# A change to a kernel

A Trainium2 kernel in Tile. Each change is traced through the code before it is run; then its result is given, and at the end why.

## The inputs

From the reference program:

~~~python
D_MODEL = 1024
BATCH = 1
SEQ = 256
DEPTH = 2
D_MIX = D_MODEL
HEAD_DIM = 64
RWKV_WIDTH = D_MIX // 2
RWKV_HEADS = RWKV_WIDTH // HEAD_DIM
MOBA_WIDTH = D_MIX - RWKV_WIDTH
MOBA_HEADS = MOBA_WIDTH // HEAD_DIM
DECAY_LORA = 64
ICLR_LORA = 64
GATE_LORA = 128
RWKV_PROJ = 3 * RWKV_WIDTH + DECAY_LORA + ICLR_LORA + GATE_LORA
MOBA_PROJ = 3 * MOBA_WIDTH
D_PROJ = RWKV_PROJ + MOBA_PROJ
LNX_EPS = 64e-5
MOBA_BLOCK = 256
MOBA_TOPK = 3
MOBA_Q_CHUNK = 16
REL_BUCKETS = 32
REL_MAX_DISTANCE = 1024
MEM_LEN = 256
XATTN_HEADS = 4
XATTN_HEAD_DIM = D_MODEL // XATTN_HEADS
D_FF = ((8 * D_MODEL // 3 + 127) // 128) * 128
FFN_RES_WEIGHT = 0.5
NORM_EPS = 1e-6
kernel_name = "hybrid_rwkv7_moba_macaron"
_drawn_inputs = setup_inputs
def setup_inputs(seed: int = 0) -> dict:
    key = jax.random.key(seed)
    ks = iter(jax.random.split(key, 40))
    f32 = jnp.float32
    def nrm(shape, scale):
        return scale * jax.random.normal(next(ks), shape, f32)
    def dense(fan_in, fan_out):
        return nrm((DEPTH, fan_in, fan_out), fan_in ** -0.5)
    def gain(n):
        return 1.0 + nrm((DEPTH, n), 0.02)
    W = RWKV_WIDTH
    return {
        "x": nrm((BATCH, SEQ, D_MODEL), 1.0),
        "mem": nrm((BATCH, MEM_LEN, D_MODEL), 1.0),
        "rel_bias": nrm((MOBA_HEADS, REL_BUCKETS), 0.5),
        "final_norm_g": 1.0 + nrm((D_MODEL,), 0.02),
        "ffn1_norm_g": gain(D_MODEL),
        "ffn1_w_in": dense(D_MODEL, 2 * D_FF),
        "ffn1_w_out": dense(D_FF, D_MODEL),
        "mix_norm_g": gain(D_MODEL),
        "w_mix_in": dense(D_MODEL, D_PROJ),
        "w_mix_out": dense(D_MIX, D_MODEL),
        "rwkv_mu": jax.random.uniform(next(ks), (DEPTH, RWKV_PROJ), f32),
        "rwkv_w0": jnp.linspace(-6.0, -1.0, W, dtype=f32)[None, :] + nrm((DEPTH, W), 0.1),
        "rwkv_w_up": nrm((DEPTH, DECAY_LORA, W), 0.5 * DECAY_LORA ** -0.5),
        "rwkv_a0": nrm((DEPTH, W), 0.1),
        "rwkv_a_up": dense(ICLR_LORA, W),
        "rwkv_g_up": dense(GATE_LORA, W),
        "rwkv_k_k": 0.85 + nrm((DEPTH, W), 0.02),
        "rwkv_k_a": 1.0 + nrm((DEPTH, W), 0.02),
        "rwkv_r_k": nrm((DEPTH, RWKV_HEADS, HEAD_DIM), 0.1),
        "rwkv_ln_g": gain(W),
        "rwkv_ln_b": nrm((DEPTH, W), 0.02),
        "xattn_norm_g": gain(D_MODEL),
        "mem_norm_g": gain(D_MODEL),
        "xattn_w_q": dense(D_MODEL, D_MODEL),
        "xattn_w_kv": dense(D_MODEL, 2 * D_MODEL),
        "xattn_w_o": dense(D_MODEL, D_MODEL),
        "ffn2_norm_g": gain(D_MODEL),
        "ffn2_w_in": dense(D_MODEL, 2 * D_FF),
        "ffn2_w_out": dense(D_FF, D_MODEL),
    }
def setup_inputs(seed=0):
    import zlib
    import numpy as np
    out = dict(_drawn_inputs(seed))
    spreads = {}
    factors = {'final_norm_g': 3.007,
     'ffn1_norm_g': 4.018,
     'rwkv_w_up': 2.992,
     'rwkv_a0': 2.693,
     'rwkv_k_k': 8.0,
     'rwkv_k_a': 4.998,
     'rwkv_ln_g': 5.605,
     'rwkv_ln_b': 5.243,
     'xattn_norm_g': 8.0,
     'mem_norm_g': 8.0,
     'ffn2_norm_g': 5.361}
    for name, (base, spread) in spreads.items():
        noise = np.random.default_rng([zlib.crc32(name.encode()), seed]).standard_normal(out[name].shape)
        drawn = base * np.exp(spread * noise) if base else spread * noise
        out[name] = jnp.asarray(drawn.astype(out[name].dtype))
    for name, factor in factors.items():
        out[name] = (out[name] * factor).astype(out[name].dtype)
    return out
~~~

## The kernel

This version passes the check below. Parts that the changes do not touch are left out, as marked.

~~~python
import math
from functools import partial
from itertools import islice
from contextlib import ExitStack, nullcontext
import concourse.bass as bass
import concourse.tile as tile
from concourse import mybir
FT = mybir.dt.float32
FR = mybir.dt.float32r
I32 = mybir.dt.int32
AF = mybir.ActivationFunctionType
OP = mybir.AluOpType
AX = mybir.AxisListType
D = 1024
S = 256
L = 2
DFF = 2816
NB = DFF // 256
KT = D // 128
CH = 64
NCH = S // CH
NORM_EPS = 1e-6
LNX_EPS = 64e-5
DECAY_C = math.exp(-0.5)
NEG = -1e30
XA, XBB, XY = 1.3, 0.0, 1.2
XI, XM, XC, XG = 1.0, 2.6, 1.2, 1.0
SQ = 3
AF_, AO = (7, 5), (3, 3)
HN, HM = 2, ("square", "scaled")
CU = {"b": 1, "ffn": 1, "out": 1, "tail": 2, "a": 2, "q": 2, "qk": 1, "v": 1, "w": 1}
RS = -0.5 * (3.0 / 8.0) ** 3
WB = 5
HEAP = {"e": 15, "xn": 4, "kv": 2, "sv": 2, "mo": 6, "ym": 2}
SMALL = {"k1": 6, "k2": 4, "k3": 2, "k4": 4, "n16": 4, "n8": 4, "n1": 6, "nr": 4}
BANKS = {"acc": 4, "tr": 2, "pm": 2}
G_FFN1, G_MIX, G_XA, G_MEM, G_FFN2 = 0, 8, 16, 24, 32
P_MU, P_W0, P_A0, P_KK, P_KA, P_RK, P_LNG, P_LNB = 40, 54, 58, 62, 66, 70, 74, 78
NPAR = 82
C_ID, C_MB, C_MK, C_BO, C_IND, C_SCAN, C_EYE, C_PAR = 0, 128, 256, 384, 512, 514, 770, 1026
NCON = 1028
def body(tc, ctx, I, out):
    nc = tc.nc
    cons = ctx.enter_context(tc.tile_pool(name="cons", bufs=1))
    wp = ctx.enter_context(tc.tile_pool(name="wp", bufs=1))
    hp = ctx.enter_context(tc.tile_pool(name="hp", bufs=1))
    sp = ctx.enter_context(tc.tile_pool(name="sp", bufs=1))
    ps = ctx.enter_context(tc.tile_pool(name="ps", bufs=1, space=bass.MemoryType.PSUM))
    dr = ctx.enter_context(tc.tile_pool(name="dr", bufs=1, space=bass.MemoryType.DRAM))
    V = nc.vector
    A = nc.scalar
    count = [0]
    loads = []
    marks, hold = {}, []
    def nm(p):
        count[0] += 1
        return f"{p}{count[0]}"
    def H(shape, dt=FT, name="h", tag="e"):
        return hp.tile(shape, dt, name=nm(name), tag=tag, bufs=HEAP[tag])
    def SM(shape, dt=FT, name="s", tag="sm"):
        return sp.tile(shape, dt, name=nm(name), tag=tag, bufs=SMALL.get(tag, 8))
    def BANK(tag):
        return ps.tile([128, 512], FT, name=nm(tag), tag=tag, bufs=BANKS[tag])
    def tt(out_, a, b, op):
        return V.tensor_tensor(out=out_, in0=a, in1=b, op=op)
    def stt(out_, a, s, b, op0, op1):
        V.scalar_tensor_tensor(out_, a, s, b, op0=op0, op1=op1)
    def copy(out_, in_, **k):
        return A.activation(out_, in_, AF.Copy, **k)
    def split(hi, lo, src):
        c = copy(hi, src)
        tt(lo, src, hi.bitcast(FT), OP.subtract)
        return c.ins
    def in_two(z):
        return z[:, 0:256], z[:, 256:512]
    def after(ins):
        return tc.issue_after(ins[0]) if ins else nullcontext()
    def mm(o, a, b, start=True, stop=True):
        nc.tensor.matmul(o, a, b, start=start, stop=stop, skip_group_check=True)
    def mm3(o, a, b, first, last):
        mm(o, a[0], b[0], first, False)
        mm(o, a[0], b[1], False, False)
        mm(o, a[1], b[0], False, last)
    def load(src, cuts, heap=False):
        raw = wp.tile([128, 2048], FT, name=nm("raw"), tag="raw", bufs=2)
        loads.append(nc.sync.dma_start(raw, src).ins)
        halves, pieces = [], []
        for i in range(2):
            if heap:
                hi, lo = (H([128, 1024], FR, "wb") for _ in range(2))
            else:
                hi, lo = (wp.tile([128, 1024], FR, name=nm(t), tag=t, bufs=WB) for t in ("whi", "wlo"))
# ... lines 93 to 98 left out
    def unit(src, cuts, heap=False, behind=()):
        halves, pieces = preload.pop() if preload else load(src, cuts, heap)
        with ExitStack() as st:
            if hold and hold.pop():
                for m in HM:
                    st.enter_context(tc.issue_after(marks[m]))
            for i, z in enumerate(pieces):
                with after(behind if 2 * i >= len(pieces) else []):
                    split(*z)
        return halves
    def rsqrt(v, n, tag):
        r = SM([128, n], name="rs", tag=tag)
        t = SM([128, n], name="rt", tag=tag)
        V.tensor_scalar(r.bitcast(I32), v.bitcast(I32), -0.5, float(0x5F3759DF), op0=OP.mult, op1=OP.add)
        def square():
            if n == 1:
                stt(t, r, v, r, OP.mult, OP.mult)
            else:
                tt(t, r, r, OP.mult)
                tt(t, t, v, OP.mult)
        square()
        stt(t, t, -10.0 / 3.0, t, OP.add, OP.mult)
        stt(r, t, 5.0, r, OP.add, OP.mult)
        square()
        stt(r, t, -3.0 * (8.0 / 3.0) ** 2, r, OP.add, OP.mult)
        return r
    x = [cons.tile([128, D], FT, name=f"x{t}") for t in range(2)]
    con = cons.tile([128, NCON], FT, name="con")
    par = cons.tile([128, L, NPAR], FT, name="par")
    nc.scalar.dma_start(par[:, 0, 0:8], I["params"][:, 0, 0:8])
    ident = con[:, C_ID:C_ID + 128]
    omu = cons.tile([128, L, 14], FT, name="omu")
    aux = cons.tile([128, L, 12], FT, name="aux")
    def constants(i):
        with tc.issue_after(loads[-1]):
            c = slice(128 + 225 * i, 353 + 225 * i)
            nc.sync.dma_start(con[:, c], I["consts"][:, c])
    def aux_params():
        with tc.issue_after(loads[-1]):
            nc.sync.dma_start(par[:, 0, 8:NPAR], I["params"][:, 0, 8:NPAR])
            nc.sync.dma_start(par[:, 1, :], I["params"][:, 1, :])
        V.tensor_scalar(omu, par[:, :, P_MU:P_MU + 14], -1.0, 1.0, op0=OP.mult, op1=OP.add)
        V.tensor_scalar(aux[:, :, 0:4], par[:, :, P_KK:P_KK + 4], -RS, None, op0=OP.mult)
        V.tensor_scalar(aux[:, :, 4:8], par[:, :, P_KA:P_KA + 4], -1.0, None, op0=OP.mult)
        V.tensor_scalar(aux[:, :, 8:12], par[:, :, P_LNG:P_LNG + 4], RS, None, op0=OP.mult)
    def norm_rows(xt):
        ss = SM([128, 2], name="ss", tag="n2")
        for n in range(2):
            junk = SM([128, 512], name="junk", tag="k2")
            marks["square"] = A.activation(junk, xt[:, n * 512:(n + 1) * 512], AF.Square, scale=1.0 / 32.0,
                                           accum_out=ss[:, n:n + 1]).ins
        v = SM([128, 1], name="v", tag="n1")
        V.tensor_scalar(v, ss[:, 0:1], ss[:, 1:2], NORM_EPS, op0=OP.add, op1=OP.add)
        return rsqrt(v, 1, "n1")
    def spread(rs):
        p = BANK("tr")
        for t, r in enumerate(rs):
            rb = SM([128, 128], name="rb", tag="k1")
            V.tensor_scalar(rb, r.to_broadcast([128, 128]), RS, None, op0=OP.mult)
            nc.tensor.transpose(p[:, t * 128:(t + 1) * 128], rb, ident)
        rT = H([128, S], name="rT", tag="mo")
        copy(rT, p[:, 0:S])
        return rT
    def norm_T(xt, t, put):
        r = norm_rows(xt)
        for n in range(2):
            xs = SM([128, 512], name="xs", tag="k2")
            marks["scaled"] = V.tensor_scalar(xs, xt[:, n * 512:(n + 1) * 512], r, RS, op0=OP.mult,
                                              op1=OP.mult).ins
            p = BANK("tr").rearrange("p (k t) -> p k t", k=4)
            for k in range(4):
                nc.tensor.transpose(p[:, k, :], xs[:, k * 128:(k + 1) * 128], ident)
            put(n, p)
    def XT(tag="xn"):
        return [H([128, 2, 2, S], FR, "xt", tag) for _ in range(4)]
    def tok(xT, k, t):
        return tuple(xT[k // 2][:, k % 2, i, t * 128:(t + 1) * 128] for i in range(2))
    def feat(xT, k):
        return tuple(xT[k // 2][:, k % 2, i, :] for i in range(2))
    def put_pair(xT, j, src):
        split(xT[j][:, :, 0, :], xT[j][:, :, 1, :], src)
    def normed(g):
        xT = []
        def do(t, pieces=()):
# ... lines 183 to 185 left out
            def put(n, p):
                for k in range(4):
                    kk = 4 * n + k
                    hi, lo = tok(xT, kk, t)
                    with after(last[-1:]):
                        c = copy(hi, p[:, k, :], scale=g[:, kk:kk + 1]).ins
                    stt(lo, p[:, k, :], g[:, kk:kk + 1], hi.bitcast(FT), OP.mult, OP.subtract)
                    if pieces:
                        with after([c]):
                            last.append(split(*pieces[kk]))
            norm_T(x[t], t, put)
            return last
        return xT, do
    def proj_b(xT, ws):
        ws = [tuple(a.rearrange("p (k n) -> p k n", k=2) for a in h) for h in ws]
        acc = []
        for t in range(2):
            acc.append(BANK("acc"))
            for k in range(KT):
                mm3(acc[t], tok(xT, k, t), tuple(a[:, k % 2, :] for a in ws[k // 2]),
                    k == 0, k == KT - 1)
            yield acc[t]
    ready = []
    def ahead(src, u):
        if u == 0:
            ready.clear()
        ready.extend(unit(src[u], CU["b"], True))
    def col_a(acc, xT, w):
        w = tuple(a.rearrange("p (k m) -> p k m", k=KT) for a in w)
        for k in range(KT):
            mm3(acc, tuple(a[:, k, :] for a in w), feat(xT, k), k == 0, k == KT - 1)
    def proj_a(xT, src, cuts):
        acc = BANK("acc").rearrange("p (c t) -> p c t", c=2)
        for c, w in enumerate(unit(src, cuts)):
            col_a(acc[:, c, :], xT, w)
        return acc
    def proj_out(lhs, src, nk, scale, post, following=None, split_tail=False):
        acc = [[BANK("acc") for _ in range(2)] for _ in range(2)]
        nu = nk // 2
        def do(w, k, t, n):
            mm3(acc[t][n], lhs(k, t), tuple(a[:, n * 512:(n + 1) * 512] for a in w),
                k == 0, k == nk - 1)
# ... lines 228 to 239 left out
        for t in range(2):
# ... lines 241 to 244 left out
            for n in range(2):
# ... lines 246 to 250 left out
                else:
                    tt(xs, acc[t][n], xs, OP.add)
            post(t)
            if t and following is not None:
                hold[:] = [1] * HN
            yield
    def run(gen):
        for _ in gen:
            pass
    def ffn(xT, w_in, w_out, post, following, early=None, first=None, scale=None):
        early = early or {}
        hT = [None] * (DFF // 256)
        def put_h(j, i, p):
            if hT[j] is None:
                hT[j] = H([128, 2, 2, S], FR, "hT")
            split(hT[j][:, i, 0, :], hT[j][:, i, 1, :], p)
        p = BANK("tr").rearrange("p (k t) -> p k t", k=2)
        for t, acc in enumerate(first or proj_b(xT, ready)):
            h = SM([128, 256], name="h", tag="k1")
            A.activation(h, acc[:, 0:256], AF.Silu, **({"scale": scale[0][t]} if scale else {}))
            tt(h, acc[:, 256:512], h, OP.mult)
            for k in range(2):
                nc.tensor.transpose(p[:, k, t * 128:(t + 1) * 128], h[:, k * 128:(k + 1) * 128], ident)
        hT[0] = H([128, 2, 2, S], FR, "hT")
        put_pair(hT, 0, p)
# ... lines 276 to 300 left out
        mems.extend(H([128, 4, S], name="memT", tag="sv") for _ in range(2))
# ... lines 302 to 323 left out
    def mem_load(l):
        if l == 0:
            return mems
        m = [H([128, 4, S], name="memT", tag="sv") for _ in range(2)]
        for n in range(2):
            nc.gpsimd.dma_start(m[n].rearrange("p c t -> p (c t)"), scr_mem[n])
        return m
    def mem_operand(m):
        mT = XT()
        for j in range(4):
            src = m[j // 2][:, 2 * (j % 2):2 * (j % 2) + 2, :]
            copy(mT[j][:, :, 0, :], src)
            marks["memory" if j else "first"] = tt(mT[j][:, :, 1, :], src, mT[j][:, :, 0, :].bitcast(FT), OP.subtract).ins
        return mT
    def xattn(l, xT, kTf, vx, post, following):
# ... lines 339 to 345 left out
        P_ = {}
        def scores(h):
            put_pair(qT, h, proj_a(xT, I["w_q"][l, h], CU["q"]))
            s = BANK("pm").rearrange("p (t m) -> p t m", t=2)
            for t in range(2):
                for k in range(2):
                    mm3(s[:, t, :], tok(qT, 2 * h + k, t), feat(kT, 2 * h + k), k == 0, k == 1)
            m = SM([128, 2], name="m", tag="n2")
            V.tensor_reduce(m, s, axis=AX.X, op=OP.max)
            V.tensor_scalar(m, m, -1.0 / 16.0, None, op0=OP.mult)
            e = SM([128, 2, S], name="e", tag="k2")
# ... lines 357 to 364 left out
        def mixv(h):
            e = P_[h]
            p = BANK("tr").rearrange("p (k t) -> p k t", k=2)
            for t in range(2):
                for k in range(2):
                    nc.tensor.transpose(p[:, k, t * 128:(t + 1) * 128],
                                        e[:, t, k * 128:(k + 1) * 128], ident)
            pT = tuple(SM([128, 2, S], FR, name="pT", tag="k2") for _ in range(2))
            split(pT[0], pT[1], p)
            o = BANK("pm").rearrange("p (c t) -> p c t", c=2)
            for c in range(2):
                for k in range(2):
# ... lines 377 to 382 left out
        for h in range(4):
            scores(h)
            if h:
                mixv(h - 1)
        og = proj_out(lambda k, t: tok(oT, k, t), I["w_o"][l], KT, None, post, following)
        next(og)
        mixv(3)
        run(og)
    scr_t = dr.tile([8, 384], FT, name="scr_t")
    scr_b = dr.tile([128, 8 * 384], FT, name="scr_b")
    table = []
    def bias_load():
        oh = SM([32, S], name="oh", tag="k2")
        rel = SM([32, 8], name="rel", tag="n16")
        table.extend((rel, oh))
        with tc.issue_after(loads[-1]):
            nc.sync.dma_start(oh, I["onehot"])
            nc.sync.dma_start(rel, I["rel_t"])
    def moba_bias():
        rel, oh = table
        u = SM([8, 384], name="u", tag="k2")
        V.memset(u[:, 256:384], NEG)
        p = BANK("pm")
        mm(p[0:8, 0:S], rel, oh)
        copy(u[:, 0:S], p[0:8, 0:S], scale=8.0)
        nc.gpsimd.dma_start(scr_t, u)
    def bias_copies(i):
        t = scr_t[:, :]
        with tc.issue_after(loads[-1]):
            nc.gpsimd.dma_start(scr_b[16 * i:16 * i + 16],
                                bass.AP(tensor=t.tensor, offset=t.offset, ap=[[0, 16], [1, 8 * 384]]))
    def moba(qT, kT, v, yT):
        scr = scr_b[:, :]
        cols = (slice(0, 128), slice(128, 384))
        probs, pTs = {}, {}
        def load_bias(p):
            if p < 4:
                bias[p] = SM([128, 2, S], name="bp", tag="k3")
                nc.gpsimd.dma_start(bias[p], bass.AP(
                    tensor=scr.tensor, offset=scr.offset + 2 * p * 384 + 127,
                    ap=[[8 * 384 - 1, 128], [384, 2], [1, S]]))
        bias = {}
        load_bias(0)
        yield 0.0
        def scores(p):
            load_bias(p + 1)
            s = [BANK("acc") for _ in range(2)]
            for t in range(2):
                for e in range(2):
                    r = half(e)
                    mm(s[e][:, cols[t]], qT[p // 2][r, p % 2, t * 128:(t + 1) * 128],
                       kT[p // 2][r, p % 2, 0:(t + 1) * 128])
            probs[p] = []
# ... lines 436 to 448 left out
        def turned(p):
            lg = probs.pop(p)
            q = [BANK("acc")[:, 0:384].rearrange("p (k t) -> p k t", k=3) for _ in range(2)]
            for e in range(2):
                for k in range(3):
                    nc.tensor.transpose(q[e][:, k, :], lg[e][:, k * 128:(k + 1) * 128], ident)
            pT = [SM([128, 3, 128], name="mpT", tag="k4") for _ in range(2)]
            for e in range(2):
                copy(pT[1 - e], q[1 - e])
            pTs[p] = pT
        def values(p):
            pT = pTs.pop(p)
            o = BANK("acc")
            for t in range(2):
                for k in range(t + 1):
                    for e in range(2):
                        h = 2 * p + e
                        mm(o[half(e), t * 128:(t + 1) * 128], v[k][:, h * 64:h * 64 + 64],
                           pT[e][:, t + k, :], k == 0, k == t)
            split(yT[0][:, p, :], yT[1][:, p, :], o[:, 0:S])
        scores(0)
        yield 1.0
        for p in range(4):
            if p < 3:
                scores(p + 1)
                yield 1.0
            turned(p)
            yield 0.7
            values(p)
            yield 1.0
    scr_mem = dr.tile([2, 128, D], FT, name="scr_mem")
    UA = cons.tile([128, 16, 32], FT, name="UA")
    nc.gpsimd.memset(UA, 0.0)
    def half(e):
        return slice(e * 64, e * 64 + 64)
    def rwkv(l, xT, yT):
        P = lambda c, p: par[:, l, c + p:c + p + 1]
        X = lambda c, p: aux[:, l, c + p:c + p + 1]
        f2 = lambda z: z.rearrange("p c t -> p (c t)")
        ch = lambda z: z.rearrange("p c (n t) -> p c n t", n=NCH)
        ups = H([128, 1024], name="ups")
        nc.gpsimd.dma_start(ups, I["ups"][l])
        def shifted(u, dst):
            acc = proj_a(xT, I["w_mixa"][l, u], CU["a"])
            for c in range(2):
                ct = 2 * u + c
                copy(dst[:, c, :], acc[:, c, :], scale=omu[:, l, ct:ct + 1])
                stt(dst[:, c, 1:S], acc[:, c, 0:S - 1], P(P_MU, ct), dst[:, c, 1:S], OP.mult, OP.add)
        wa = SM([128, 2, S], name="wa", tag="k2")
        shifted(0, wa)
        A.activation(wa[0:64, 0, :], wa[0:64, 0, :], AF.Tanh)
        A.activation(wa[:, 1, :], wa[:, 1, :], AF.Sigmoid)
        k, r, v = (H([128, 4, S], name="rkv") for _ in range(3))
        shifted(1, k[:, 0:2])
        sg, a, g, G1 = (H([128, 4, S], name=n) for n in ("sg", "a", "g", "G1"))
        low = [[BANK(tag).rearrange("p (c t) -> p c t", c=2) for _ in range(2)] for tag in ("pm", "tr")]
        for p in range(4):
            for which in range(2):
                rr = half(which)
                mm(low[p // 2][which][:, p % 2, :], ups[rr, p * 128:(p + 1) * 128], wa[rr, 0, :])
        for p in range(4):
            for which in range(2):
                A.activation((sg, a)[which][:, p, :], low[p // 2][which][:, p % 2, :], AF.Sigmoid,
                             bias=P((P_W0, P_A0)[which], p))
        for j in range(2):
            ac = BANK("acc").rearrange("p (c t) -> p c t", c=2)
            for c in range(2):
                p = 2 * j + c
                mm(ac[:, c, :], ups[:, 512 + p * 128:512 + (p + 1) * 128], wa[:, 1, :])
            for c in range(2):
                V.tensor_scalar(G1[:, 2 * j + c, :], ac[:, c, :], X(8, 2 * j + c), None, op0=OP.mult)
            copy(g[:, 2 * j:2 * j + 2, :], ac)
        shifted(2, k[:, 2:4])
        kk = H([128, 4, S], name="kk")
        sq = H([128, 4, S], name="sq")
        for p in range(4):
            V.tensor_scalar(kk[:, p, :], k[:, p, :], X(0, p), None, op0=OP.mult)
        A.activation(sq, kk, AF.Square, scale=1.0 / RS)
        Lc = H([128, 4, S], name="Lc")
        for p in range(4):
            V.tensor_tensor_scan(Lc[:, p, :], con[:, C_SCAN:C_SCAN + S], sg[:, p, :], 0.0,
                                 op0=OP.mult, op1=OP.add)
        G = H([128, 4, S], name="G")
        A.activation(G, Lc, AF.Exp, scale=-DECAY_C)
        Gi = H([128, 4, S], name="Gi")
        A.activation(Gi, Lc, AF.Exp, scale=DECAY_C)
        shifted(3, r[:, 0:2])
        pn = BANK("pm")
        for t in range(2):
            for p in range(4):
                mm(pn[:, t * 8 + 2 * p:t * 8 + 2 * p + 2], sq[:, p, t * 128:(t + 1) * 128],
                   con[:, C_IND:C_IND + 2])
        nv = SM([128, 16], name="nv", tag="n16")
        V.tensor_scalar(nv, pn[:, 0:16], 1e-24, None, op0=OP.max)
        rn = rsqrt(nv, 16, "n16")
        rb = H([128, 16, 64], name="rb")
        V.tensor_copy(rb, rn[:, :, None].to_broadcast([128, 16, 64]))
        km = H([128, 4, S], name="km")
        for p in range(4):
            A.activation(km[:, p, :], a[:, p, :], AF.Identity, bias=X(4, p), scale=P(P_KA, p))
        stt(f2(km), f2(km), 1.0, f2(k), OP.add, OP.mult)
        shifted(4, r[:, 2:4])
        for j in range(2):
            nb = BANK("tr").rearrange("p (c t) -> p c t", c=2)
            for c in range(2):
                for t in range(2):
                    s0 = t * 8 + 2 * (2 * j + c)
                    nc.tensor.transpose(nb[:, c, t * 128:(t + 1) * 128], rb[:, s0:s0 + 2, :], ident)
            tt(kk[:, 2 * j:2 * j + 2, :], nb, kk[:, 2 * j:2 * j + 2, :], OP.mult)
        stt(f2(a), f2(a), -1.0, f2(kk), OP.mult, OP.mult)
        shifted(5, v[:, 0:2])
        shifted(6, v[:, 2:4])
        pv = lambda z, cp: ch(z)[:, :, 2 * cp:2 * cp + 2, :].rearrange("p c n t -> p n c t")
        uc = lambda e: slice(e * 64, e * 64 + 64)
        dc = lambda e: slice((1 - e) * 64, (1 - e) * 64 + 64)
        BK = [H([128, 2, 4, 128], name="BK") for _ in range(2)]
        for cp in range(2):
            tt(BK[cp][:, :, :, 0:64], pv(a, cp), pv(Gi, cp), OP.mult)
            tt(BK[cp][:, :, :, 64:128], pv(km, cp), pv(Gi, cp), OP.mult)
        BV = km
        for p in range(4):
            stt(BV[:, p, :], r[:, p, :], P(P_RK, p), km[:, p, :], OP.mult, OP.mult)
        ZL = [[None, None] for _ in range(2)]
        for cp in range(2):
            two = lambda z: ch(z)[:, :, 2 * cp:2 * cp + 2, :]
            tt(two(kk)[:, :, :, 1:64], two(kk)[:, :, :, 1:64], two(G)[:, :, :, 0:63], OP.mult)
            tt(two(r), two(r), two(G), OP.mult)
            for e in range(2):
                hs = half(e)
                ZL[e][cp] = H([128, 2, 4, 128], name="ZL")
                copy(ZL[e][cp][hs, :, :, uc(e)], pv(kk, cp)[hs])
                copy(ZL[e][cp][hs, :, :, dc(e)], pv(r, cp)[hs])
        yield XA
        yield XBB
        XB = [H([128, 2, 4, 128], name="XB") for _ in range(2)]
        BT = [H([128, 2, 4, 128], name="BT") for _ in range(2)]
        quads = [slice(32 * b, 32 * b + 32) for b in range(4)]
        UD = SM([128, 16, 4, 4, 2], name="UD", tag="k2")
        for c in range(NCH):
            cp, cc = divmod(c, 2)
            pxs = [BANK(("pm", "tr")[cc]).rearrange("p (c t) -> p c t", c=4) for _ in range(2)]
            for p in range(4):
                for e in range(2):
                    hs = half(e)
                    for i in range(2):
                        mm(pxs[i][half(e ^ i), p, :], BK[cp][hs, cc, p, half(i)], ZL[e][cp][hs, cc, p, :])
            tt(XB[cp][:, cc], pxs[0], con[:, None, C_MB:C_MB + 128].to_broadcast([128, 4, 128]), OP.mult)
            for e in range(2):
                ho = half(1 - e)
                tt(ZL[e][cp][ho, cc], pxs[1][ho], con[ho, None, C_MK:C_MK + 128].to_broadcast([64, 4, 128]),
                   OP.mult)
            yield 2 * XY
            if cc:
                for b in range(4):
                    c0 = (b // 2) * 64 + (b % 2) * 32
                    z = XB[cp][quads[b], :, :, c0:c0 + 32]
                    copy(UD[quads[b], :, 2 * cp:2 * cp + 2].rearrange("p i n c b -> p (n c) b i"),
                         z.rearrange("p n c (b i) -> p (n c) b i", b=2))
                    r16 = slice(32 * b, 32 * b + 16)
                    nc.gpsimd.tensor_copy(UA[r16, cp * 8:cp * 8 + 8, 16:32],
                                          z[0:16, :, :, 16:32].rearrange("p n c t -> p (n c) t"))
        yield None
        UT = SM([128, 16, 2, 16], name="UT", tag="k2")
        V.transpose(UT.rearrange("p i b j -> p (i b j)"), UD.rearrange("p i n c b -> p (i n c b)"))
        both = SM([128, 512], name="both", tag="k2")
        ub, mb = (z.rearrange("p (a b) -> p a b", a=16) for z in in_two(both))
        ud, md = (z.rearrange("p (x r) -> p x r", x=2)[:, :, c:c + 128].rearrange(
            "p x (a b) -> p x a b", a=8)[:, :, :, c:c + 8] for z, c in ((both[:, 0:272], 0), (both[:, 240:512], 8)))
        par2 = [con[:, C_PAR + i:C_PAR + i + 1] for i in range(2)]
        ubT = ub.rearrange("p i j -> p j i")
        V.tensor_scalar(ubT, UT[:, :, 0, :], par2[0], None, op0=OP.mult)
        stt(ubT, UT[:, :, 1, :], par2[1], ubT, OP.mult, OP.add)
        nc.gpsimd.tensor_copy(mb, con[:, C_EYE:C_EYE + 256].rearrange("p (a b) -> p a b", a=16))
        for c in range(NCH):
            cp, cc = divmod(c, 2)
            pb = BANK(("tr", "pm")[cc]).rearrange("p (c t) -> p c t", c=4)
            for p in range(4):
                nc.tensor.transpose(pb[:, p, :], BK[cp][:, cc, p, :], ident)
            copy(BT[cp][:, cc, :, 0:64], pb[:, :, 0:64])
            for e in range(2):
                copy(BT[cp][half(1 - e), cc, :, 64:128], pb[half(e), :, 64:128])
        for i in range(6, -1, -1):
            n = 7 - i
            if n == 1:
                V.tensor_copy(md[:, :, 7, 6], ud[:, :, 6, 7])
                continue
            pr = SM([128, 2, n, n], name="pr", tag="k1")
            with after([marks["memory"]] if n == 2 else []):
                tt(pr, md[:, :, i + 1:8, i + 1:8],
                   ud[:, :, i, None, i + 1:8].to_broadcast([128, 2, n, n]), OP.mult)
            V.tensor_reduce(md[:, :, i + 1:8, i], pr, axis=AX.X, op=OP.add)
            yield 2 * XI
        lo, hi = slice(0, 8), slice(8, 16)
        pr = SM([128, 8, 8, 8], name="pr", tag="k2")
        um2 = SM([128, 8, 8], name="um2", tag="k1")
        tt(pr, mb[:, hi, None, hi].to_broadcast([128, 8, 8, 8]),
           ub[:, None, lo, hi].to_broadcast([128, 8, 8, 8]), OP.mult)
        V.tensor_reduce(um2, pr, axis=AX.X, op=OP.add)
        yield 2 * XI
        pr = SM([128, 8, 8, 8], name="pr", tag="k2")
        tt(pr, um2[:, :, None, :].to_broadcast([128, 8, 8, 8]),
           mb[:, lo, lo].rearrange("p l c -> p c l")[:, None, :, :].to_broadcast([128, 8, 8, 8]), OP.mult)
        V.tensor_reduce(mb[:, hi, lo], pr, axis=AX.X, op=OP.add)
        M, W2 = (SM([128, 16, 32], name=n, tag="k2") for n in ("M", "W2"))
        for z, zz in ((mb.rearrange("p a b -> p b a"), M), (mb, W2)):
            ex = SM([128, 16, 2, 16], name="ex", tag="k2")
            for b in range(2):
                V.tensor_scalar(ex[:, :, b, :], z, par2[b], None, op0=OP.mult)
            marks["inverse"] = V.transpose(zz.rearrange("p n (b i) -> p i n b", b=2), ex.rearrange("p i b j -> p (i b j)")).ins
        W = H([128, 16, 64], name="W")
        for e in range(2):
            nc.gpsimd.memset(W[e * 64 + 32:e * 64 + 64, :, 0:32], 0.0)
        SV = []
        pvt = []
        def values(c):
            if c >= NCH:
                return
            sv = H([128, 4, 2, 2, 64], name="SV", tag="sv")
            t, f = divmod(c, 2)
            if f == 0:
                pvt[:] = [BANK("tr").rearrange("p (c t) -> p c t", c=4)]
                for p in range(4):
                    nc.tensor.transpose(pvt[0][:, p, :], v[:, p, t * 128:(t + 1) * 128], ident)
            for e in range(2):
                copy(sv[half(1 - e), :, e, :, :],
                     pvt[0][half(f), :, None, e * 64:e * 64 + 64].to_broadcast([64, 4, 2, 64]))
            SV.append(sv)
        values(0)
        for e in range(2):
            nc.gpsimd.memset(SV[0][half(e), :, e, 0, :], 0.0)
        hq = [slice(e * 64, e * 64 + 32) for e in range(2)]
        hr = [slice(e * 64 + 32, e * 64 + 64) for e in range(2)]
        def inverse(cp):
            ix = slice(cp * 8, cp * 8 + 8)
            at = lambda i: cp * 8 + i
            T1, TB = (SM([128, 8, 32], name=n, tag="k1") for n in ("T1", "TB"))
            p1 = BANK("tr")[:, 0:256].rearrange("p (c t) -> p c t", c=8)
            for i in range(8):
                for q in quads:
                    mm(p1[q, i, :], UA[q, at(i), :], M[q, at(i), :])
            copy(T1, p1)
            yield XM
            p2, p3 = (z.rearrange("p (c t) -> p c t", c=8) for z in in_two(BANK("tr")))
            for i in range(8):
                for q in hq:
                    mm(p3[q, i, :], W2[q, at(i), :], T1[q, i, :])
            for q in hq:
                tt(M[q, ix, :], p3[q], M[q, ix, :], OP.add)
            yield XM / 2
            for i in range(8):
                for q in quads:
                    mm(p2[q, i, :], T1[q, i, :], W2[q, at(i), :])
            for z, c in ((hr, slice(32, 64)), (hq, slice(0, 32))):
                for q in z:
                    tt(W[q, ix, c], p2[q], W2[q, ix, :], OP.add)
            yield XM / 2
            p4 = BANK("tr")[:, 0:256].rearrange("p (c t) -> p c t", c=8)
            for i in range(8):
                for e in range(2):
                    mm(p4[hr[e], i, :], XB[cp][hq[e], i // 4, i % 4, e * 64 + 32:e * 64 + 64],
                       M[hq[e], at(i), :])
            for e in range(2):
                copy(TB[hr[e]], p4[hr[e]])
            yield XM
            p5 = BANK("tr")[:, 0:256].rearrange("p (c t) -> p c t", c=8)
            for i in range(8):
                for e in range(2):
                    mm(p5[hq[e], i, :], TB[hr[e], i, :], W[hr[e], at(i), 32:64])
            for e in range(2):
                copy(W[hq[e], ix, 32:64], p5[hq[e]])
# ... lines 719 to 722 left out
        for j in range(2):
            pb = BANK("pm").rearrange("p (c t) -> p c t", c=2)
            for c in range(2):
                mm(pb[:, c, :], con[:, C_BO:C_BO + 128], BV[:, 2 * j + c, :])
            tt(BV[:, 2 * j:2 * j + 2, :], pb, v[:, 2 * j:2 * j + 2, :], OP.mult)
        for p in range(4):
            stt(BV[:, p, :], BV[:, p, :], P(P_LNB, p), g[:, p, :], OP.add, OP.mult)
# ... lines 730 to 732 left out
        def chunk(c):
            cp, cc = divmod(c, 2)
            pz = BANK("pm").rearrange("p (c e t) -> p c e t", c=4, e=2)
            sv = SV[c]
            def from_state(part):
                for p in range(4):
                    for e in range(2):
                        o = half(e ^ part)
                        mm(pz[o, p, part, :], ZL[e][cp][:, cc, p, o], sv[:, p, e, 0, :], part == 0 and p == 0,
                           False)
            from_state(0)
            R = SM([128, 4, 64], name="R", tag="k1")
# ... lines 745 to 747 left out
            yield XC
            pa = BANK("pm").rearrange("p (s c t) -> p s c t", s=2, c=4)
            for p in range(4):
                for e in range(2):
                    mm(pa[half(e), 0, p, :], W[half(e), c * 4 + p, :], R[half(e), p, :])
            copy(sv[half(0), :, 0, 1, :], pa[half(0), 0])
            V.tensor_copy(sv[half(1), :, 1, 1, :], pa[half(1), 0])
            yield XC
            from_state(1)
            if c < NCH - 1:
                for p in range(4):
                    for e in range(2):
                        mm(pa[half(e), 1, p, :], BT[cp][:, cc, p, half(e)], sv[:, p, e, 1, :])
                ge = ch(G)[:, :, c, 63:64].to_broadcast([128, 4, 64])
                st = SM([128, 4, 64], name="st", tag="k1") if c else None
                for e in range(2):
                    hs = half(e)
                    src = pa[hs, 1]
                    if c:
                        tt(st[hs], src, sv[hs, :, e, 0, :], OP.add)
                        src = st[hs]
                    tt(SV[c + 1][hs, :, e, 0, :], src, ge[hs], OP.mult)
# ... lines 770 to 808 left out
    def mix(l, xT, post):
# ... lines 810 to 830 left out
        def lhs(k, t):
            if k < 4:
                return tuple(a[:, k, t * 128:(t + 1) * 128] for a in ym)
            return tuple(a[:, k - 4, :] for a in yr[t])
        og = proj_out(lhs, I["w_mixo"][l], KT, None, post, split_tail=True)
        def pieces(xT, src, dst):
            acc = BANK("acc").rearrange("p (c t) -> p c t", c=2)
            for c, w in enumerate(unit(src, CU["qk"])):
                col_a(acc[:, c, :], xT, w)
                if c:
                    copy(dst, acc)
                yield 2.6
# ... lines 843 to 846 left out
        def early():
            for j in range(2):
                for i, z in enumerate((q, k)):
                    yield from pieces(xT, I["w_mixa"][l, 7 + 2 * i + j], z[j])
        def late(mT):
            kT.extend(H([128, 4, S], name="kT", tag="kv") for _ in range(2))
            for u in range(4):
                yield from pieces(mT, I["w_k"][l, u], kT[u // 2][:, 2 * (u % 2):2 * (u % 2) + 2, :])
        def others(mT):
            yield from v_block(mT, 0)
            ks = late(mT)
            yield from islice(ks, 4)
            for i, w in enumerate(att):
                yield w
                if i in (2, 5, 8, 10):
                    yield from islice(ks, 1)
            yield from ks
            for _ in islice(og, 2):
                yield 5.2
# ... lines 866 to 878 left out
        run(og)
        return kT, (v, lambda: run(v_block(mT, 1)))
    norms = [(l, g) for l in range(L) for g in (G_FFN1, G_MIX, G_XA, G_FFN2)]
    ops = [normed(par[:, l, g:g + 8]) for l, g in norms]
    def last(t):
        r = norm_rows(x[t])
        o = H([128, D], name="o")
        for n in range(2):
            s = slice(n * 512, (n + 1) * 512)
            tt(o[:, s], x[t][:, s], gf[:, s], OP.mult)
        for n in range(2):
            s = slice(n * 512, (n + 1) * 512)
            if n:
                copy(o[:, s], o[:, s], scale=r)
# ... lines 893 to 897 left out
    def start():
        warm, lut = (SM([128, 128], name=n, tag="k3") for n in ("warm", "lut"))
        V.memset(warm, 0.0)
        nc.gpsimd.memset(lut[:, 0:1], 0.0)
        A.activation(lut[:, 0:1], lut[:, 0:1], AF.Silu)
        pw = BANK("pm")
        for _ in range(8):
            mm(pw[:, 0:128], warm, warm)
        g = par[:, 0, G_FFN1:G_FFN1 + 8]
        first = []
# ... lines 908 to 914 left out
        raw = wp.tile([128, 2048], FT, name=nm("raw"), tag="raw", bufs=2)[:, 0:1536]
# ... lines 916 to 918 left out
        for t in range(2):
            nc.sync.dma_start(x[t], I["x"][t])
        nc.scalar.dma_start(con[:, C_ID:C_ID + 128], I["consts"][:, C_ID:C_ID + 128])
        acc = [BANK("acc") for _ in range(2)]
        for k in range(KT):
            if k % 2 == 0:
                w = [wp.tile([128, 2, 512], FR, name=nm(t), tag=t, bufs=WB) for t in ("whi", "wlo")]
# ... lines 926 to 931 left out
            for i, j in ((0, 0), (1, 0), (0, 1)):
                for t in range(2):
                    mm(acc[t], tok(xT0, k, t)[i], b[j], k == 0 and i + j == 0, k == KT - 1 and j == 1)
        r = [norm_rows(x[t]) for t in range(2)]
        rT = spread(r)
# ... lines 937 to 951 left out
    gf = None
    for l in range(L):
        xT = [o[0] for o in ops[4 * l:4 * l + 4]]
        post = [o[1] for o in ops[4 * l + 1:4 * l + 5]]
        ffn(xT[0] if l else xT0, I["w_f1i"][l], I["w_f1o"][l], post[0], I["w_mixb"][l],
            *(() if l else (early, first, scale)))
        kT, vx = mix(l, xT[1], post[1])
        xattn(l, xT[2], kT, vx, post[2], I["w_f2i"][l])
        if l == L - 1:
            gf = H([128, D], name="gf")
            nc.gpsimd.dma_start(gf, bass.AP(tensor=I["gfin"].tensor, offset=I["gfin"].offset,
                                            ap=[[0, 128], [1, D]]))
            V.tensor_scalar(gf, gf, RS, None, op0=OP.mult)
        ffn(xT[3], I["w_f2i"][l], I["w_f2o"][l], post[3], I["w_f1i"][l + 1] if l < L - 1 else None)
def _consts(np):
    c = np.zeros((128, NCON), np.float32)
    c[:, C_ID:C_ID + 128] = np.eye(128, dtype=np.float32)
    s, t = np.arange(64)[:, None], np.arange(64)[None, :]
    strict, incl = (s < t).astype(np.float32), (s <= t).astype(np.float32)
    even, odd = np.concatenate([strict, incl], 1), np.concatenate([incl, strict], 1)
    c[0:64, C_MB:C_MB + 128], c[64:128, C_MB:C_MB + 128] = even, odd
    c[0:64, C_MK:C_MK + 128], c[64:128, C_MK:C_MK + 128] = odd, even
    for e in range(2):
        c[e * 64:e * 64 + 64, C_BO + e * 64:C_BO + e * 64 + 64] = 1.0
        c[e * 64:e * 64 + 64, C_IND + e] = 1.0
    c[:, C_SCAN:C_SCAN + S] = (np.arange(S) % CH != 0).astype(np.float32)
    for e in range(2):
        c[e::2, C_PAR + e] = 1.0
    c[:, C_EYE:C_EYE + 256] = np.eye(16, dtype=np.float32).reshape(1, 256)
    return c
def _onehot(np):
    n = np.arange(255, -1, -1)
    nf = np.maximum(n, 1).astype(np.float32)
    large = 16 + (np.log(nf / np.float32(16)) / np.float32(math.log(64.0)) * np.float32(16)).astype(np.int32)
    b = np.where(n < 16, n, np.minimum(large, 31))
    return (np.arange(32)[:, None] == b[None, :]).astype(np.float32)
def _layout(np, z):
    z = {k: np.asarray(v) for k, v in z.items()}
    def k_rows(w, kt, n):
        l, k, _ = w.shape
        return np.ascontiguousarray(
            w.reshape(l, k // (128 * kt), kt, 128, n).transpose(0, 1, 3, 2, 4)).reshape(l, -1, 128, kt * n)
    def col_pairs(w):
        l, _, n = w.shape
        return np.ascontiguousarray(
            w.reshape(l, KT, 128, n // 256, 2, 128).transpose(0, 3, 2, 4, 1, 5)).reshape(l, n // 256, 128, 2048)
    def blocks(w):
        l, _, n = w.shape
        w = w.reshape(l, 2, 4, 128, n // 512, 512).transpose(0, 4, 1, 3, 2, 5)
        return np.ascontiguousarray(w).reshape(l, n // 256, 128, 2048)
    def gate_up(w):
        g, u = w[:, :, :DFF], w[:, :, DFF:]
        first = blocks(np.concatenate([g[:, :, :256], u[:, :, :256]], 2))
        rest = np.stack([g[:, :, 256:].reshape(L, D, -1, 128), u[:, :, 256:].reshape(L, D, -1, 128)], 3)
        return np.concatenate([first, col_pairs(rest.reshape(L, D, -1))], 1)
    def first_block(x, w):
        w = np.concatenate([w[:, :256], w[:, DFF:DFF + 256]], 1).reshape(KT, 128, 512).transpose(1, 0, 2)
        return np.ascontiguousarray(np.concatenate([w, x.reshape(S, KT, 128).transpose(2, 1, 0)], 2))
    wi = z["w_mix_in"]
    W = 512
# ... lines 1012 to 1017 left out
    def cols(a):
        return a.reshape(L, -1, 128).transpose(0, 2, 1)
    mu = z["rwkv_mu"]
    mu = np.concatenate([mu[:, 3 * W:], mu[:, W:2 * W], mu[:, 0:W], mu[:, 2 * W:3 * W]], 1)
# ... lines 1022 to 1026 left out
    return {
        "x": z["x"].reshape(2, 128, D),
        "first": first_block(z["x"], z["ffn1_w_in"][0]),
        "mem": z["mem"].reshape(2, 128, D),
        "memt": np.ascontiguousarray(z["mem"].reshape(S, KT, 128).transpose(2, 1, 0)),
        "rel_t": np.ascontiguousarray(z["rel_bias"].T),
        "gfin": z["final_norm_g"],
# ... lines 1034 to 1049 left out
def kernel(**inputs):
# ... lines 1051 to 1055 left out
    I = {k[3:-5]: nc.dram_tensor(k, a.shape, mybir.dt.from_np(a.dtype), kind="ExternalInput").ap()
         for k, a in arrays.items()}
    out = nc.dram_tensor("out_0_dram", (1, S, D), FT, kind="ExternalOutput").ap()
# ... lines 1059 to 1064 left out
~~~

## The check

Each version is built for the chip and then run in the instruction-level simulator with its race detector on. The run must end, and the outputs must be finite and agree with the reference within bounds. A version can fail by a data race, a semaphore race, a deadlock, NaN or inf, wrong values, a read of memory that it has not written, or a refusal by the build. The simulator fills memory that was never written with NaN and refuses most reads of bytes that still belong to an earlier tile. Tile gives a tile its slot at its first write; tiles of one tag take their slots in the order in which the code first writes them, while other ready work may be reordered; a deadlock over slots is found when the kernel is built.

## Change 1, to the kernel above

~~~diff
--- before.py
+++ after.py
@@ -37,8 +37,8 @@
 G_FFN1, G_MIX, G_XA, G_MEM, G_FFN2 = 0, 8, 16, 24, 32
 P_MU, P_W0, P_A0, P_KK, P_KA, P_RK, P_LNG, P_LNB = 40, 54, 58, 62, 66, 70, 74, 78
 NPAR = 82
-C_ID, C_MB, C_MK, C_BO, C_IND, C_SCAN, C_EYE, C_PAR = 0, 128, 256, 384, 512, 514, 770, 1026
-NCON = 1028
+C_ID, C_MB, C_MK, C_BO, C_IND, C_SCAN, C_HB, C_HM, C_PAR = 0, 128, 256, 384, 512, 640, 896, 1024, 1028
+NCON = 1030
 def body(tc, ctx, I, out):
     nc = tc.nc
     cons = ctx.enter_context(tc.tile_pool(name="cons", bufs=1))
@@ -486,6 +486,8 @@
         X = lambda c, p: aux[:, l, c + p:c + p + 1]
         f2 = lambda z: z.rearrange("p c t -> p (c t)")
         ch = lambda z: z.rearrange("p c (n t) -> p c n t", n=NCH)
+        pv = lambda z, cp: ch(z)[:, :, 2 * cp:2 * cp + 2, :].rearrange("p c n t -> p n c t")
+        quads = [slice(32 * b, 32 * b + 32) for b in range(4)]
         ups = H([128, 1024], name="ups")
         nc.gpsimd.dma_start(ups, I["ups"][l])
         def shifted(u, dst):
@@ -534,31 +536,29 @@
         A.activation(Gi, Lc, AF.Exp, scale=DECAY_C)
         shifted(3, r[:, 0:2])
         pn = BANK("pm")
-        for t in range(2):
-            for p in range(4):
-                mm(pn[:, t * 8 + 2 * p:t * 8 + 2 * p + 2], sq[:, p, t * 128:(t + 1) * 128],
-                   con[:, C_IND:C_IND + 2])
-        nv = SM([128, 16], name="nv", tag="n16")
-        V.tensor_scalar(nv, pn[:, 0:16], 1e-24, None, op0=OP.max)
-        rn = rsqrt(nv, 16, "n16")
-        rb = H([128, 16, 64], name="rb")
-        V.tensor_copy(rb, rn[:, :, None].to_broadcast([128, 16, 64]))
+        for p in range(4):
+            for n in range(NCH):
+                mm(pn[quads[n], 0:64], con[:, C_IND + 32 * p:C_IND + 32 * p + 32], sq[:, p, n * 64:n * 64 + 64],
+                   p == 0, p == 3)
+        nv = SM([128, 64], name="nv", tag="k1")
+        V.tensor_scalar(nv, pn[:, 0:64], 1e-24, None, op0=OP.max)
+        rn = rsqrt(nv, 64, "k1")
+        rh = SM([128, 4, 64], name="rh", tag="k1")
+        tt(rh, rn[:, None, :].to_broadcast([128, 4, 64]),
+           con[:, C_HM:C_HM + 4, None].to_broadcast([128, 4, 64]), OP.mult)
         km = H([128, 4, S], name="km")
         for p in range(4):
             A.activation(km[:, p, :], a[:, p, :], AF.Identity, bias=X(4, p), scale=P(P_KA, p))
         stt(f2(km), f2(km), 1.0, f2(k), OP.add, OP.mult)
         shifted(4, r[:, 2:4])
-        for j in range(2):
-            nb = BANK("tr").rearrange("p (c t) -> p c t", c=2)
-            for c in range(2):
-                for t in range(2):
-                    s0 = t * 8 + 2 * (2 * j + c)
-                    nc.tensor.transpose(nb[:, c, t * 128:(t + 1) * 128], rb[:, s0:s0 + 2, :], ident)
-            tt(kk[:, 2 * j:2 * j + 2, :], nb, kk[:, 2 * j:2 * j + 2, :], OP.mult)
+        nb = [BANK("tr").rearrange("p (n c t) -> p n c t", n=2, c=4) for _ in range(2)]
+        for n in range(NCH):
+            mm(nb[n // 2][:, n % 2], con[quads[n], C_HB:C_HB + 128], rh[quads[n]])
+        for cp in range(2):
+            tt(pv(kk, cp), nb[cp], pv(kk, cp), OP.mult)
         stt(f2(a), f2(a), -1.0, f2(kk), OP.mult, OP.mult)
         shifted(5, v[:, 0:2])
         shifted(6, v[:, 2:4])
-        pv = lambda z, cp: ch(z)[:, :, 2 * cp:2 * cp + 2, :].rearrange("p c n t -> p n c t")
         uc = lambda e: slice(e * 64, e * 64 + 64)
         dc = lambda e: slice((1 - e) * 64, (1 - e) * 64 + 64)
         BK = [H([128, 2, 4, 128], name="BK") for _ in range(2)]
@@ -582,7 +582,6 @@
         yield XBB
         XB = [H([128, 2, 4, 128], name="XB") for _ in range(2)]
         BT = [H([128, 2, 4, 128], name="BT") for _ in range(2)]
-        quads = [slice(32 * b, 32 * b + 32) for b in range(4)]
         UD = SM([128, 16, 4, 4, 2], name="UD", tag="k2")
         for c in range(NCH):
             cp, cc = divmod(c, 2)
@@ -618,7 +617,8 @@
         ubT = ub.rearrange("p i j -> p j i")
         V.tensor_scalar(ubT, UT[:, :, 0, :], par2[0], None, op0=OP.mult)
         stt(ubT, UT[:, :, 1, :], par2[1], ubT, OP.mult, OP.add)
-        nc.gpsimd.tensor_copy(mb, con[:, C_EYE:C_EYE + 256].rearrange("p (a b) -> p a b", a=16))
+        nc.gpsimd.memset(both[:, 256:512], 0.0)
+        nc.gpsimd.memset(both[:, 256:512:17], 1.0)
         for c in range(NCH):
             cp, cc = divmod(c, 2)
             pb = BANK(("tr", "pm")[cc]).rearrange("p (c t) -> p c t", c=4)
@@ -973,11 +973,13 @@
     c[0:64, C_MK:C_MK + 128], c[64:128, C_MK:C_MK + 128] = odd, even
     for e in range(2):
         c[e * 64:e * 64 + 64, C_BO + e * 64:C_BO + e * 64 + 64] = 1.0
-        c[e * 64:e * 64 + 64, C_IND + e] = 1.0
+        for p in range(4):
+            c[e * 64:e * 64 + 64, C_IND + 32 * p + 2 * p + e] = 1.0
+            c[2 * p + e::32, C_HB + e * 64:C_HB + e * 64 + 64] = 1.0
+            c[2 * p + e::32, C_HM + p] = 1.0
     c[:, C_SCAN:C_SCAN + S] = (np.arange(S) % CH != 0).astype(np.float32)
     for e in range(2):
         c[e::2, C_PAR + e] = 1.0
-    c[:, C_EYE:C_EYE + 256] = np.eye(16, dtype=np.float32).reshape(1, 256)
     return c
 def _onehot(np):
     n = np.arange(255, -1, -1)
~~~

### Trace

1. The diff, hunk by hunk.
   - Constants: `C_EYE` goes. `C_IND` grows to 128 columns at 512, `C_SCAN` moves to 640, `C_HB` is 896, `C_HM` 1024, `C_PAR` 1028, and `NCON` goes from 1028 to 1030.
   - `pv` and `quads` move to the top of `rwkv`.
   - The norm sums become 16 matmuls into `pn[quads[n], 0:64]`. `nv` and the `rsqrt` tiles move from tag "n16" to "k1", `rh` is new on "k1", and the heap tile `rb` goes.
   - The transposes into `nb` become four K=32 matmuls into two "tr" banks, followed by two multiplies into `kk`.
   - The old definitions of `pv` and `quads` are removed.
   - The copy of the identity into `mb` becomes two GpSimd memsets on `both`.
   - `_consts` fills the new columns and drops the eye.

2. Column layout. 512+4·32=640, 640+256=896, 896+128=1024, 1024+4=1028, 1028+2=1030. No ranges overlap, and `_consts` writes each range under its new name. The host array is therefore right. Whether all of it reaches SBUF is a separate question, taken next.

3. Who writes `con`? Two DMAs are printed. `con[:, C_ID:C_ID + 128]` covers columns 0..127. `constants(i)` uses `c = slice(128 + 225 * i, 353 + 225 * i)`, which the diff does not touch.
   - i=0 covers 128..352, i=1 covers 353..577, i=2 covers 578..802, i=3 covers 803..1027.
   - Before the change 128+4·225=1028=`NCON`, an exact fit.
   - Now columns 1028 and 1029 lie beyond i=3. A call with i=4 would ask for 1028..1252 of a 1030-column tile, which is out of bounds.
   - The callers of `constants` are in left-out lines, but the diff does not change them. The 225-column stride fits the old width in exactly four trips, and five would already have overrun it.
   - No printed line writes columns 1028..1029 any other way. `con` is the only tile of its tag in pool "cons", the first pool opened, so no earlier tile left values there.

4. Who reads those columns? `par2 = [con[:, C_PAR + i:C_PAR + i + 1] for i in range(2)]` now names exactly 1028 and 1029. The first reader is `V.tensor_scalar(ubT, UT[:, :, 0, :], par2[0], None, op0=OP.mult)`, in layer 0, with the [128,1] column as its pointer scalar. All 128 partitions of it were never written. The next line reads `par2[1]`, and the `ex` loop reads both again. NaN there would go through `ub` to `mb`, `M`, `W2`, `W` and the output. This fault does not depend on the schedule.

5. Other constants. Columns 512..639 (`C_IND`) straddle i=1 and i=2, 640..895 straddle i=2 and i=3, and 896..1027 (`C_HB`, `C_HM`) are in i=3. All are written, so the new norm path reads loaded bytes.

6. Norm sums. For p=0, n=0 the stationary is `con[:, 512:544]` (K=128, M=32), the moving is `sq[:, 0, 0:64]`, and the output is partitions 0..31.
   - n=3 writes partitions 96..127. Each n has its own quadrant.
   - start comes at p=0 for each quadrant. The Trainium skill states that `first_mm` clears the bank only on the quadrants written, so the four interleaved groups do not clear each other.
   - Row 32n+2p+e receives the sum over head half e of pair p. Rows 8..31 of each quadrant get 0, are raised to 1e-24, and give a finite `rsqrt`.
   - Rounding aside, the values match the old ones.

7. Tag "k1": `nv`, r, t and `rh` make four tiles against six slots, the largest 256 floats, the same as `R`. They are consumed in order: `nv` ends at the second `square`, t at the last `stt`, r at `rh`. No cycle over slots shows. Losing `rb` only relieves tag "e".

8. Spread matmuls. n=0 reads partitions 0..31 and writes `nb[0][:, 0]`, columns 0..255, on all four quadrants. n=1 reads partitions 32..63 and writes columns 256..511 of the same bank and quadrants. n=2 and n=3 do the same in `nb[1]`.
   - Values: `C_HB` sends row 2p+e to output half e, and `rh` is masked by `C_HM` to column block p. That is right.
   - Could the two writes collide? The Trainium skill says that two TensorE writes from different row tiles of one tiling mode into one bank × quadrant raise a PSUM collision, and that nothing but software keeps them apart. MATMULs on different row groups run together, starting about 4 ns apart.
   - Nothing waits between n=0 and n=1. The older code keeps such row tiles in separate banks: `low[p // 2][which]`, `s[e]` in `moba`.
   - This is a second genuine hazard, and it comes earlier in program order than step 4. Both instructions are on one in-order queue, so whether the race detector marks it is not shown by any printed line.

9. `kk` multiply: `pv(kk, cp)` is [128, 2, 4, 64] and matches `nb[cp]`. There is one PSUM input and one SBUF input, which is legal on VectorE.

10. Memsets. `both[:, 256:512:17]` names 256, 273, ..., 511: sixteen entries, the diagonal of 16×16. Both memsets are on GpSimd over SBUF, and each core writes its own partitions both times. The contents equal the old eye. This closes.

11. Weighing. Step 8 may be flagged as a bank conflict, depending on whether the detector models row tiles. Step 4 is certain on every schedule: `C_PAR` has moved past the last column that the four 225-wide loads bring in. The forecast is a read of never-written `con` columns, visible as NaN if the read itself is let through. The PSUM conflict is the main alternative.

Verdict before the run: it reads memory that it has not written, or goes out of bounds (chance of passing: 3 in 100).

### Result

The version failed with a data race.

~~~text
PsumBankConflict: PSUM bank conflict (core 0): PE WRITE(tr429_2498) and the earlier PE WRITE(tr429_2498) both use PSUM bank 7, partitions 0-31, and nothing orders them: the earlier instruction is PE instruction #1302 and engine PE is only synchronized with PE instructions through #1253. PSUM collision: two Tensor Engine matmuls from different row tiles (stationary operands at SBUF partitions 0 and 32, tiling mode 32x128) write the same PSUM bank quadrant (partitions 0-127 and 0-127) without ordering. The PE array runs different row tiles of one tiling mode concurrently; on trn2 this is NRT error 1004 (PSUM_COLLISION) at 4 or more fp32 columns per matmul and silently wrong sums at 1-2 columns.
Prior Instruction I-2500 :  PE Matmult wait:S[DVE_49]>=330 out=[dt.float32@tr429_2498_set:[[512, 128], [1, 256]]] in=[dt.float32@rh421_2423_set:[[256, 32], [1, 256]], dt.float32@con_74_set+896:[[1030, 32], [1, 128]]] start_tensor_calc=True stop_tensor_calc=True tile_size=(32, 128) tile_position=(0, 0) 
Current Instruction I-2501 :  PE Matmult out=[dt.float32@tr429_2498_set+256:[[512, 128], [1, 256]]] in=[dt.float32@rh421_2423_set+8192:[[256, 32], [1, 256]], dt.float32@con_74_set+33856:[[1030, 32], [1, 128]]] start_tensor_calc=True stop_tensor_calc=True tile_size=(32, 128) tile_position=(32, 0)  update:S[PE_49]+=2
~~~

## Trying a fix

Step 8 found it: I-2500 and I-2501 are n=0 and n=1, row tiles 0 and 32, both in `nb[0]`, `tr429_2498`; `nb[1]` repeats it. The patch gives each row tile here its own bank. Steps 3 and 4's unloaded `con` columns 1028..1029 need covering too.

~~~diff
--- before.py
+++ after.py
@@ -132,5 +132,5 @@
     def constants(i):
         with tc.issue_after(loads[-1]):
-            c = slice(128 + 225 * i, 353 + 225 * i)
+            c = slice(128 + 226 * i, min(354 + 226 * i, NCON))
             nc.sync.dma_start(con[:, c], I["consts"][:, c])
     def aux_params():
@@ -552,9 +552,9 @@
         stt(f2(km), f2(km), 1.0, f2(k), OP.add, OP.mult)
         shifted(4, r[:, 2:4])
-        nb = [BANK("tr").rearrange("p (n c t) -> p n c t", n=2, c=4) for _ in range(2)]
+        nb = [BANK(("tr", "pm")[n // 2])[:, 0:256].rearrange("p (c t) -> p c t", c=4) for n in range(NCH)]
         for n in range(NCH):
-            mm(nb[n // 2][:, n % 2], con[quads[n], C_HB:C_HB + 128], rh[quads[n]])
-        for cp in range(2):
-            tt(pv(kk, cp), nb[cp], pv(kk, cp), OP.mult)
+            mm(nb[n], con[quads[n], C_HB:C_HB + 128], rh[quads[n]])
+        for n in range(NCH):
+            tt(ch(kk)[:, :, n, :], nb[n], ch(kk)[:, :, n, :], OP.mult)
         stt(f2(a), f2(a), -1.0, f2(kk), OP.mult, OP.mult)
         shifted(5, v[:, 0:2])
~~~

Four live banks, two "tr" and two "pm", give every row tile its own bank; `low` already holds the same four at once, and `pn` is free once `nv` is computed. The loads cover 128..353, 354..579, 580..805 and 806..1029, provided the left-out callers pass i = 0 to 3, as the old exact fit suggests. The four multiplies cover the 256 tokens of `kk` once. The main risk is another caller pattern or a value fault not yet reached. Chance of passing: 88 in 100.

The patched version passed the check.

The run confirms that four banks end the conflict and that the loads write the `con` columns read, so the guess at the callers of `constants` held; it was not run on a chip. The patch cures the fault and keeps the K=32 matmuls. It gives up the two wide multiplies for four narrower ones, and `pv` no longer needs its early place. No run tested the 226 stride alone.

## Why change 1 failed

The rule is in the Trainium skill's PSUM page and in the message: different row tiles of one tiling mode may not access one bank and quadrant together, disjoint columns included, and software must order them. By that page a chip is harmed too, with error 1004 at these widths. The kernel before the change transposed `rb` at K=128 with no row tiles, so the four transposes into each bank could share it.

The trace in hindsight. Step 8 found the exact pair but closed with "whether the race detector marks it is not shown by any printed line". The check includes a race detector, and the collision is a hardware rule that step 8 itself had cited; the one in-order queue it mentioned does not separate row tiles. Step 11 then went wrong by ranking step 4 first as "certain on every schedule". The collision pair is just as fixed in the code: same bank, same quadrants, adjacent on PE, no wait. It also comes earlier, as step 8 had noted, since the `par2` reads come after the `kk` product and the `UT` transpose.

Step 4's fault was never reached, so no run shows it. The printed slices for i = 0 to 3 do stop at column 1027, while `C_PAR` is 1028. The patched version does not have it: the fourth slice ends at column 1029.

To carry over. When a change brings in matmuls that use only some rows of the array, K=32 or K=64 say, and whose operands start at different partitions, check that no two from different row tiles of one tiling mode write the same PSUM bank and quadrant with no wait or explicit drain between, even at disjoint columns. Where dependences fix the order, rank such a pair by its place in program order against other faults that show only in the run.
